# A change to a kernel

A Trainium2 kernel in Tile. Each change is traced through the code before it is run; then its result is given, and at the end why.

## The inputs

From the reference program:

~~~python
D_MODEL = 1024
BATCH = 1
SEQ = 256
DEPTH = 2
N_EVEN = (DEPTH + 1) // 2
N_ODD = DEPTH // 2
RMS_EPS = 1e-6
GDN_HEADS = 4
GDN_DK = 128
GDN_DV = 128
GDN_QK_W = GDN_HEADS * GDN_DK
GDN_V_W = GDN_HEADS * GDN_DV
GDN_CONV = 4
GDN_CHUNK = 64
POOL_WINDOWS = (2, 4, 8, 16)
POOL_GROUPS = len(POOL_WINDOWS)
POOL_GROUP_W = 128
POOL_W = POOL_GROUPS * POOL_GROUP_W
EVEN_QKV = 2 * GDN_QK_W + GDN_V_W
EVEN_IN = EVEN_QKV + GDN_V_W + 2 * GDN_HEADS + POOL_W
EVEN_OUT = GDN_V_W + POOL_W
DIL_PATTERNS = ((128, 1), (512, 4), (2048, 16))
ATT_GROUPS = len(DIL_PATTERNS)
ATT_HEADS = 8
ATT_DH = 128
ATT_W = ATT_HEADS * ATT_DH
ODD_IN = ATT_GROUPS * 3 * ATT_W
ATT_BLOCK = 128
D_FF = 2816
FFN_CONV = 3
GRID_W = 64
CTX_LEN = 256
Q_BLOCK = 128
EPS = 1e-6
ROPE_THETA = 10000.0
A_HEADS = 6
A_KV_HEADS = 2
A_GROUP = A_HEADS // A_KV_HEADS
A_HEAD_DIM = 128
A_Q_WIDTH = A_HEADS * A_HEAD_DIM
A_KV_WIDTH = A_KV_HEADS * A_HEAD_DIM
B_GROUPS = 4
B_GROUP_DIM = 64
C_HEADS = 8
C_QK_DIM = 64
def setup_inputs(seed=0):
    out = dict(first_inputs(seed))
    for name, value in second_inputs(seed + 1).items():
        if name != "x":
            out[name + "_2"] = value
    return out
def setup_inputs(seed=0):
    import zlib
    import numpy as np
    out = dict(_drawn_inputs(seed))
    spreads = {}
    factors = {'norm_mix': 4.188,
     'norm_ffn': 3.589,
     'gdn_norm': 7.6,
     'att_q_norm': 8.0,
     'att_k_norm': 8.0,
     'ffn_conv_b': 8.0,
     'c_lambda_q2_2': 8.0,
     'c_lambda_k2_2': 8.0,
     'b_ada_2': 3.149,
     'a_q_gain_2': 8.0,
     'a_k_gain_2': 8.0,
     'b_gain_2': 4.051,
     'w_group_2': 3.149,
     'b_group_2': 8.0,
     'w_router_2': 3.728,
     'b_router_2': 7.594,
     'w_gate_2': 2.824}
    for name, (base, spread) in spreads.items():
        noise = np.random.default_rng([zlib.crc32(name.encode()), seed]).standard_normal(out[name].shape)
        drawn = base * np.exp(spread * noise) if base else spread * noise
        out[name] = jnp.asarray(drawn.astype(out[name].dtype))
    for name, factor in factors.items():
        out[name] = (out[name] * factor).astype(out[name].dtype)
    return out
~~~

## The kernel

This version passes the check below. Parts that the changes do not touch are left out, as marked.

~~~python
import math
from contextlib import ExitStack
import numpy as np
import concourse.bass as bass
import concourse.tile as tile
from concourse import mybir
from concourse._compat import with_exitstack
F32 = mybir.dt.float32
F32R = mybir.dt.float32r
I32 = mybir.dt.int32
AF = mybir.ActivationFunctionType
ALU = mybir.AluOpType
# ... lines 13 to 15 left out
P = 128
D = 1024
KT = 8
T = 256
NE = 16
FENCE = 0
LATER = 200
MORE = 3
PARTS = 2
# ... lines 25 to 31 left out
def _vec_layout():
    cols, at = {}, 0
# ... lines 34 to 47 left out
def _layout(parts):
    out, at = {}, 0
# ... lines 50 to 53 left out
def _rope_consts(dim):
    rows, grid = T // 64, 64
    row = np.broadcast_to(np.arange(rows, dtype=np.float32)[:, None], (rows, grid)).reshape(-1)
    col = np.broadcast_to(np.arange(grid, dtype=np.float32)[None, :], (rows, grid)).reshape(-1)
    half = dim // 2
# ... lines 59 to 62 left out
    for s, pos in ((0, row), (1, col)):
        ang = (pos[:, None] * inv).astype(np.float32)
        for h in range(2):
            at = s * half + h * q
# ... lines 67 to 88 left out
        same = (i[:, None] // (2 * b)) == (i[None, :] // (2 * b))
# ... lines 90 to 176 left out
        for n, kt, nk, cw in (("w_gate_2", 4, 2, 512), ("w_up_2", 4, 2, 512), ("w_down_2", 2, 2, 1024)):
# ... lines 178 to 182 left out
def kernel_body(ctx: ExitStack, tc: tile.TileContext, a: dict, out: bass.AP, dbg: dict):
    nc = tc.nc
    s_, g_, t_ = nc.scalar, nc.gpsimd, nc.tensor
    class Fenced:
        def __init__(self, eng):
            self.eng, self.last, self.bb, self.left = eng, None, None, 0
        def __getattr__(self, name):
            f = getattr(self.eng, name)
            def call(*args, **kw):
                r = f(*args, **kw)
                if self.left and self.bb is nc.cur_bb:
                    self.left -= 1
                    tc.add_manual_dep(r.ins, self.last.name,
# ... lines 196 to 199 left out
        def fence(self, r, n):
            self.last, self.bb, self.left = r.ins, nc.cur_bb, n
    v_ = Fenced(nc.vector)
    q_ = Fenced(nc.sync)
    cp = ctx.enter_context(tc.tile_pool(name="cp", bufs=1))
    sm = ctx.enter_context(tc.tile_pool(name="sm", bufs=4))
    ps = ctx.enter_context(tc.tile_pool(name="ps", bufs=3, space=PSUM))
    dr = ctx.enter_context(tc.tile_pool(name="dr", bufs=1, space=DRAM))
    uid = [0]
    def nm(s):
        uid[0] += 1
        return f"{s}_{uid[0]}"
    def psum(tag="acc"):
        return ps.tile([P, 512], F32, tag=tag, name=nm(tag), bufs={"acc": 2, "sc": 2, "tr": 4}[tag])
# ... lines 214 to 221 left out
    C = {k: kb[:, s:e] for k, (s, e) in lay.items()}
    V = {k: vec[:, s:e] for k, (s, e) in VEC.items()}
    ident = C["ident"]
# ... lines 225 to 234 left out
    W = {"raw": ctx.enter_context(tc.tile_pool(name="wr", bufs=4)),
         "hi": ctx.enter_context(tc.tile_pool(name="wh", bufs=3))}
    ada_pool = ExitStack()
    W["ada0"] = ada_pool.enter_context(tc.tile_pool(name="ada_p", bufs=1, side="right"))
    turn = [0]
    def load_raw(src, pool="raw"):
        e = src.shape[-1]
        if pool == "raw" and MORE and "more" in W:
            turn[0] += 1
            pool = "more" if turn[0] % (4 + MORE) < MORE else "raw"
        raw = W[pool].tile([P, 2048], F32, tag="raw", name=nm("raw"))
        W["last"] = q_.dma_start(raw[:, :e], src)
        return raw, e
    def load_late(dst, src):
        r = nc.sync.dma_start(dst, src)
        tc.add_manual_dep(r.ins, W["last"].ins.name,
                          mybir.DependencyInfo(mybir.DependencyClass.NoSync, mybir.DependencyReason.DATA),
                          reason="in the order of use")
    def split(re, pool="hi"):
        raw, e = re
        hi = W[pool].tile([P, 2048], F32R, tag="hi", name=nm("hi"))
        lo = W[pool].tile([P, 2048], F32R, tag="lo", name=nm("lo"))
        for i in range(PARTS):
            sl = slice(i * e // PARTS, (i + 1) * e // PARTS)
            s_.copy(hi[:, sl], raw[:, sl])
            v_.tensor_tensor(lo[:, sl], raw[:, sl], hi[:, sl].bitcast(F32), op=ALU.subtract)
# ... lines 261 to 276 stand in the diff
            return r
    ws_ = Stream()
    fetch = ws_.get
    def split_small(pool, name, src, n):
        raw = pool.tile([P, n], F32, name=nm(name))
        load_late(raw, src)
        hi = pool.tile([P, n], F32R, name=nm(name + "h"))
        lo = pool.tile([P, n], F32R, name=nm(name + "l"))
        s_.copy(hi, raw)
        v_.tensor_tensor(lo, raw, hi.bitcast(F32), op=ALU.subtract)
        return hi, lo
    def mm3(o, lh, ll, rh, rl, first, last):
        t_.matmul(o, lh, rh, start=first, stop=False)
        t_.matmul(o, lh, rl, start=False, stop=False)
        t_.matmul(o, ll, rh, start=False, stop=last)
    def block_fm(o, wh, wl, b, cw, kt, xh, xl, k0=0, first=True, last=True,
                 order=None):
        wh3 = wh.rearrange("p (k c) -> p k c", c=cw)
        wl3 = wl.rearrange("p (k c) -> p k c", c=cw)
        for i, k in enumerate(order or range(kt)):
            mm3(o, wh3[:, k, b * P:(b + 1) * P], wl3[:, k, b * P:(b + 1) * P], xh[:, k0 + k, :], xl[:, k0 + k, :],
                first and i == 0, last and i == kt - 1)
    def bcast_cols(o, col):
        t_.transpose(o, col.to_broadcast([P, P]), ident)
# ... lines 301 to 305 left out
    class Ada:
        def __init__(self, src, bias, vecs, need):
            self.src, self.bias, self.vecs, self.need = src, bias, vecs, need
            self.mods = [cp.tile([P, 48], F32, name=nm("mods")) for _ in vecs]
            self.at = 0
            self.rows = None
            self.pending = []
        def make_rows(self):
            self.rows = [W[f"ada{i}"].tile([P, D], F32, tag=f"row{i}", name=nm("row")) for i in range(len(self.vecs))]
            for vec_, row in zip(self.vecs, self.rows):
                for k4 in range(0, KT, 4):
                    pt = psum("tr")
                    for k in range(4):
                        bcast_cols(pt[:, k * P:(k + 1) * P], vec_[:, k4 + k:k4 + k + 1])
                    s_.copy(row[:, k4 * P:(k4 + 4) * P], pt)
        def flush(self):
            for i, sl in self.pending:
                v_.tensor_tensor(self.mods[i][:, sl], self.mods[i][:, sl], self.bias[:, sl], op=ALU.add)
            self.pending = []
        def step(self):
            if self.at >= 24:
                self.flush()
                return False
            if self.rows is None:
                self.make_rows()
            raw = load_raw(self.src[self.at])[0].rearrange("p (b d) -> p b d", b=2)
            act = [i for i in range(len(self.vecs)) if self.at < self.need[i]]
            for b in range(2):
                m = 2 * self.at + b
                w = raw[:, b, :]
                for i in act:
                    col = self.mods[i][:, m:m + 1]
                    if i == 0:
                        o = w if len(act) == 1 else W["ada1"].tile([P, D], F32, tag="junk", name=nm("junk"))
# ... lines 340 to 357 left out
    def pump_until(i, at=24):
# ... lines 359 to 366 left out
        def add(self, g):
            self.gens.append(g)
# ... lines 369 to 379 left out
    side = Side()
    def mod(i, which, c):
        return adas[i].mods[which][:, c * 8:(c + 1) * 8]
    def one_plus(sc, gain=None):
# ... lines 384 to 395 left out
        v_.tensor_scalar(vv, src, scale, eps, op0=ALU.mult, op1=ALU.add)
# ... lines 397 to 399 left out
        v_.tensor_tensor(tt, y, y, op=ALU.mult)
        v_.tensor_tensor(tt, tt, hh, op=ALU.mult)
        v_.scalar_tensor_tensor(y, tt, 1.5, y, op0=ALU.add, op1=ALU.mult)
        v_.tensor_tensor(tt, y, y, op=ALU.mult)
        v_.tensor_tensor(tt, tt, vv, op=ALU.mult)
        v_.tensor_scalar(pp, tt, 0.375, -1.25, op0=ALU.mult, op1=ALU.add)
        v_.tensor_tensor(tt, tt, pp, op=ALU.mult)
# ... lines 407 to 409 left out
    nq = ctx.enter_context(tc.tile_pool(name="nq", bufs=3))
    class Norm:
        def __init__(self, x):
            self.x, self.st, self.row = x, psum("tr"), None
        def feed(self, k):
            sq = nq.tile([P, T], F32, tag="sq" if k % 2 else "ntmp", name=nm("sq"))
            s_.activation(sq, self.x[:, k, :], AF.Square)
            for tb in range(2):
                t_.matmul(self.st[:, tb:tb + 1], sq[:, tb * P:(tb + 1) * P], ones[:, 0:1], start=(k + tb == 0),
# ... lines 419 to 424 left out
        def finish(self):
            y = rsqrt(self.st[:, 0:2], 2, 1.0 / D, 1e-6)
# ... lines 427 to 435 left out
    def norm_mod(nrm, A, B, hh, hl):
        row = nrm.finish().row
        tmps = {}
        for k in range(KT + 1):
# ... lines 440 to 443 left out
            if k > 0:
                v_.scalar_tensor_tensor(hl[:, k - 1, :], tmps.pop(k - 1), B[:, k - 1:k], hh[:, k - 1, :].bitcast(F32),
                                        op0=ALU.add, op1=ALU.subtract)
    def hilo(hi, lo, src):
        s_.copy(hi, src)
        v_.tensor_tensor(lo, src, hi.bitcast(F32), op=ALU.subtract)
    def proj_add(cat_h, cat_l, streams, each=None, order=None):
        nt = cat_h.shape[-1]
        for j in range(4):
            wh, wl = fetch()
            for b in range(2):
                o = psum("sc" if b else "acc")
                block_fm(o[:, :nt], wh, wl, b, 256, KT, cat_h, cat_l, order=order)
# ... lines 457 to 463 left out
    ws_.add(*[a["ev_in"][j] for j in range(10)], *[a["ev_out"][j] for j in range(4)])
    def add_ffn(l):
        ws_.add(*[a[f"up{l}"][j] for j in range(22)], *[a[f"down{l}"][j] for j in range(16)])
    add_ffn(0)
    for h in range(8):
        ws_.add(*[a["od_qk"][3 * h + j] for j in range(3)], *[a["od_v"][2 * h + j] for j in range(2)])
    ws_.add(*[a["od_out"][j] for j in range(4)])
    add_ffn(1)
# ... lines 472 to 486 stand in the diff
    for what, j in O2:
        ws_.add(a["o2_" + what][j])
    ws_.add(*[a["o2_out"][j] for j in range(4)])
    add_moe(1, STATIC[1])
    def where(tag):
        print("ADA", tag, [q.at for q in adas])
    bst = ExitStack()
    bap = bst.enter_context(tc.tile_pool(name="bap", bufs=1, side="right"))
# ... lines 495 to 501 left out
    with ExitStack() as st:
        eo = st.enter_context(tc.tile_pool(name="eo", bufs=1))
# ... lines 504 to 507 left out
        ep = st3.enter_context(tc.tile_pool(name="ep", bufs=1))
# ... lines 509 to 520 left out
        def gates():
            o = psum("sc")
            for k in range(KT):
                mm3(o[:8, :T], bah[:, k * 8:(k + 1) * 8], bal[:, k * 8:(k + 1) * 8], hh[:, k, :], hl[:, k, :], k == 0,
# ... lines 525 to 527 left out
            pt = psum("tr")
            for tb in range(2):
                t_.transpose(pt[:, tb * 8:tb * 8 + 8], baF[:, tb * P:(tb + 1) * P], ident[:8, :8])
            yield
            ba = ep.tile([P, 2, 8], F32, name="ba")
            v_.tensor_copy(ba.rearrange("p a b -> p (a b)"), pt[:, :16])
            s_.activation(beta, ba[:, :, 0:4], AF.Exp, scale=-1.0)
# ... lines 535 to 538 left out
            s_.activation(sp, sp, AF.Exp, scale=-1.0)
# ... lines 540 to 548 left out
            pt = psum("tr")
# ... lines 550 to 574 left out
        def w2k(name, tag, bufs=1):
# ... lines 576 to 590 left out
        def gdn():
# ... lines 592 to 661 left out
            pt = tr4(lambda h: qkv[:, 4 + h, 0:P])
# ... lines 663 to 682 left out
            for h2 in range(0, 4, 2):
                ob = psum("tr")
# ... lines 685 to 692 left out
        for j in range(10):
            wh, wl = fetch()
# ... lines 695 to 733 left out
        pt = psum("tr")
# ... lines 735 to 740 left out
        for g in range(0, 4, 2):
# ... lines 742 to 744 left out
            for i in range(2):
                sc, oi = V["pool_scale"][:, g + i:g + i + 1], o[:, i * T:(i + 1) * T]
# ... lines 747 to 762 left out
    W["ada1"] = ada_pool.enter_context(tc.tile_pool(name="ada_q", bufs=1, side="right"))
    where("mix0")
    dump("x_mix0", xT.rearrange("p k t -> p (k t)"))
    def ffn(l, nrm, ups, downs, each=None):
        with ExitStack() as st:
            fp = st.enter_context(tc.tile_pool(name=f"fp{l}", bufs=1))
            ah = fp.tile([P, 22, T], F32R, name=f"f_ah{l}")
            al = fp.tile([P, 22, T], F32R, name=f"f_al{l}")
# ... lines 771 to 776 left out
            for j in range(22):
                wh, wl = fetch()
# ... lines 779 to 796 left out
                at = fp.tile([P, T], F32, tag="at", name=nm("at"), bufs=2)
# ... lines 798 to 802 left out
            for m in range(8):
                o = psum()
                for half in range(2):
                    wh, wl = fetch()
# ... lines 807 to 815 left out
    with ExitStack() as st:
        op_ = st.enter_context(tc.tile_pool(name="odp", bufs=1))
# ... lines 818 to 827 left out
        def attend(h, qk, vv, stp):
# ... lines 829 to 848 left out
            def soft(qb, sps):
                nk = (qb + 1) * P
                sc = op_.tile([P, 3, T], F32, tag="s_sc", name=nm("sc"), bufs=2)[:, :, :nk]
# ... lines 852 to 879 left out
            def store(qb, oT):
                sl = slice(qb * P, (qb + 1) * P)
# ... lines 882 to 898 left out
        for h in range(8):
# ... lines 900 to 902 left out
            for j in range(3):
                wh, wl = fetch()
# ... lines 905 to 917 left out
            for i in range(2):
                wh, wl = fetch()
                w3h = wh.rearrange("p (k c) -> p k c", c=384)
                w3l = wl.rearrange("p (k c) -> p k c", c=384)
                for tb in range(2):
                    for k in range(4):
                        kt = i * 4 + k
# ... lines 925 to 930 left out
            side.drain()
            side.add(attend(h, qk, vv, stp))
        side.drain()
# ... lines 934 to 940 left out
    hp = cst.enter_context(tc.tile_pool(name="e2x", bufs=1, side="right"))
# ... lines 942 to 948 left out
    with ExitStack() as st:
        qp = st.enter_context(tc.tile_pool(name="e2p", bufs=1))
        cat = qp.tile([P, KT, 2 * T], F32, name="q_cat")
        hp = cst.enter_context(tc.tile_pool(name="e2h", bufs=1, side="right"))
# ... lines 953 to 955 left out
        hp = st2.enter_context(tc.tile_pool(name="e2k", bufs=1))
# ... lines 957 to 964 left out
        def w2k(name):
            return hp.tile([P, 2 * T], F32, tag="w2k", name=nm(name), bufs=4)
# ... lines 967 to 971 left out
        def head_raw(o, gain, hg):
# ... lines 973 to 975 left out
            pt = psum("tr")
# ... lines 977 to 1038 left out
        def unit(h, hg, rq, blocks):
# ... lines 1040 to 1052 left out
            for i in range(n):
                s_.activation(pe[:, i * nk:(i + 1) * nk], sp_[:, i * nk:(i + 1) * nk], AF.Exp,
                              scale=rq[:, tb0 + i:tb0 + i + 1], bias=mx[:, i:i + 1], accum_out=ls[:, i:i + 1])
# ... lines 1056 to 1073 left out
        def tok_proj(evac):
            wh, wl = fetch()
            w3h = wh.rearrange("p (k c) -> p k c", c=256)
            w3l = wl.rearrange("p (k c) -> p k c", c=256)
            for tb in (2, 3, 0, 1):
                xh, xl = (hhc, hlc) if tb > 1 else (hhl, hll)
                o = psum()
                tsl = slice(tb % 2 * P, (tb % 2 + 1) * P)
                for kt in range(KT):
                    mm3(o[:, :256], xh[:, kt, tsl], xl[:, kt, tsl], w3h[:, kt, :], w3l[:, kt, :], kt == 0, kt == 7)
                evac(tb, o[:, :256])
                side.tick(2)
        side.width = 4
        wh, wl = fetch()
        for b in range(2):
            o = project(wh, wl, b)
            side.add(keys(b, o))
            side.tick()
        tok_proj(lambda tb, o: s_.copy(vt[:, tb, :], o))
        pump(E2P[0])
        for j in range(3):
            wh, wl = fetch()
            for b in range(2):
                o = project(wh, wl, b)
                side.tick(3)
                side.add(query(2 * j + b, o))
                side.tick(3)
            pump(E2P[1])
            if j == 1:
                tok_proj(lambda tb, o: s_.copy(gf[:, :, tb, :], o.rearrange("p (m c) -> p m c", m=2)))
                side.add(fourier())
                pump(E2P[2])
        cst.close()
        qp = cst.enter_context(tc.tile_pool(name="e2c", bufs=1, side="right"))
        cath = qp.tile([P, KT, 2 * T], F32R, name="q_cath")
        catl = qp.tile([P, KT, 2 * T], F32R, name="q_catl")
        side.drain()
        st2.close()
        order = (0, 1, 2, 3, 6, 7, 4, 5)
        for k in order:
            hilo(cath[:, k, :], catl[:, k, :], cat[:, k, :])
        nrmx, nrmc = Norm(xT), Norm(ctxT)
        pump_until(2, 12)
        proj_add(cath, catl, [(xT, mod(2, 0, 2), 0, nrmx), (ctxT, mod(2, 1, 2), T, nrmc)],
                 each=lambda j: pump(E2P[3]), order=order)
        cst.close()
# ... lines 1120 to 1122 left out
    ada_pool.close()
    dump("x_mix2", xT.rearrange("p k t -> p (k t)"))
    dump("c_mix2", ctxT.rearrange("p k t -> p (k t)"))
    def moe(l, streams):
        n_static = STATIC[l]
        nt = T * len(streams)
        TB = nt // P
        NT = TB * NE
        NV = 2 * TB - 1
        hrows = dr.tile([nt, D], F32, name=f"hrows{l}")
        yrows = dr.tile([2 * nt, D], F32, name=f"yrows{l}")
        more = ExitStack()
        if MORE:
            W["more"] = more.enter_context(tc.tile_pool(name=f"wm{l}", bufs=MORE, side="right"))
        ms = ExitStack()
        mp = ms.enter_context(tc.tile_pool(name=f"mp{l}", bufs=1))
        idx = mp.tile([P, 2, NE], I32, name=f"idx{l}")
        gate = mp.tile([P, NE], F32, name=f"gate{l}")
        oidx = mp.tile([P, 2, NV], I32, name=f"oidx{l}")
# ... lines 1142 to 1147 stand in the diff
        def gather(dst, col):
# ... lines 1149 to 1154 stand in the diff
            ra = ra_.enter_context(tc.tile_pool(name=f"ra{l}", bufs=1))
            rw = ra.tile([P, KT, 20], F32, name=f"rw{l}")
            nc.scalar.dma_start(rw.rearrange("p k c -> p (k c)"), a[f"router{l}"])
            lt = psum()
            h32s = []
            for nrm, A, B, g in streams:
                nrm.finish()
            for i, (nrm, A, B, g) in enumerate(streams):
                h32 = ra.tile([P, KT, T], F32, tag="h32", name=nm("h32"), bufs=len(streams))
                h32s.append(h32)
# ... lines 1165 to 1168 left out
            ls = ra.tile([20, nt], F32, name=f"ls{l}")
            s_.copy(ls, lt[:20, :nt])
            lp = psum()
            for b in range(TB):
                t_.transpose(lp[:, b * 20:(b + 1) * 20], ls[:, b * P:(b + 1) * P], ident[:20, :20])
            for b in range(TB):
                with tc.high_priority(offset=-LATER):
                    h32, tb = h32s[b // 2], b % 2
                    hr = ra.tile([P, D], F32, tag="hr", name=nm("hr"), bufs=TB)
                    for k4 in range(0, KT, 4):
                        tr = psum("sc" if k4 else "tr")
                        for k in range(k4, k4 + 4):
                            t_.transpose(tr[:, (k - k4) * P:(k - k4 + 1) * P], h32[:, k, tb * P:(tb + 1) * P], ident)
                        s_.copy(hr[:, k4 * P:(k4 + 4) * P], tr)
                    nc.scalar.dma_start(hrows[b * P:(b + 1) * P, :], hr)
            ra_.close()
# ... lines 1185 to 1193 left out
            for k in range(2):
                v_.tensor_scalar(wq[:, 0, k], C["tok"][:, :TB], -NONE, None, op0=ALU.add)
                v_.tensor_scalar(wq[:, 1, k], C["tok"][:, :TB], 2.0, k - NONE, op0=ALU.mult, op1=ALU.add)
            lg = t3("lg", 20)
            tt(lg, lp[:, :TB * 20].rearrange("p (a b) -> p a b", a=TB),
               V["rbias"][:, None, l * 20:(l + 1) * 20].to_broadcast([P, TB, 20]), ALU.add)
            def first_hot(vals, n, iota, m, oh):
                v_.tensor_reduce(m, vals, AX.X, ALU.max)
                eq = t3("eq", n)
                tt(eq, vals, ext(m, n), ALU.is_equal)
                io = iota[:, None, :].to_broadcast([P, TB, n])
# ... lines 1205 to 1207 left out
                tt(oh, io, ext(f, n), ALU.is_equal)
            gm, goh = t2("gm"), t3("goh", 4)
            first_hot(lg[:, :, 0:4], 4, C["iota4"], gm, goh)
# ... lines 1211 to 1215 left out
            oh2 = rp.tile([P, 2, TB, NE], F32, name=f"oh{l}")
            m1, m2 = t2("m1"), t2("m2")
            first_hot(em, 16, C["iota16"], m1, oh2[:, 0])
            em2 = t3("em2", 16)
            v_.scalar_tensor_tensor(em2, oh2[:, 0], -2.0 * BIG, em, op0=ALU.mult, op1=ALU.add)
            first_hot(em2, 16, C["iota16"], m2, oh2[:, 1])
# ... lines 1222 to 1224 left out
            NB = TB * NE
            As2 = As.rearrange("p a e -> p (a e)")
            t_.matmul(pre[:, :NB], C["striu"], As2, start=True, stop=True)
            t_.matmul(pre[:, NB:2 * NB], ones, As2, start=True, stop=True)
            ge = t3("ge", 4)
            tt(ge, lg[:, :, 0:4], ext(gm, 4), ALU.subtract)
            s_.activation(ge, ge, AF.Exp)
            w1, w2 = wq[:, 2, 0], wq[:, 2, 1]
            tt(w2, m2, m1, ALU.subtract)
# ... lines 1234 to 1242 left out
            qq = rp.tile([P, 2 * TB, 3, NE], F32, name=f"qq{l}")
            for i in range(3):
                tt(qq[:, :, i, :], ohs, ext(wqs[:, i], NE), ALU.mult)
            tot = pre[:, NB:2 * NB].rearrange("p (a e) -> p a e", a=TB)
            cu = rp.tile([P, TB + 1, NE], F32, name=f"cu{l}")
# ... lines 1248 to 1250 left out
            rank = t3("rank", NE)
            tt(rank, pre[:, :NB].rearrange("p (a e) -> p a e", a=TB), cu[:, :TB], ALU.add)
            tmp = rp.tile([P, 2, TB, NE], F32, name=f"tmp{l}")
            tt(tmp, oh2, rank[:, None].to_broadcast([P, 2, TB, NE]), ALU.mult)
            rk = rp.tile([P, 2 * TB], F32, name=f"rk{l}")
            v_.tensor_reduce(rk, tmp.rearrange("p k t e -> p (k t) e"), AX.X, ALU.add)
            def table(place, q, n):
                pk = rp.tile([P, 2 * TB, P], F32, tag="pk", name=nm("pk"))
                tt(pk, C["iota"][:, None, :].to_broadcast([P, 2 * TB, P]), ext(place, P), ALU.is_equal)
                pt = psum("sc")[:, :n]
                for i in range(2 * TB):
                    t_.matmul(pt, pk[:, i, :], q[:, i], start=(i == 0), stop=(i == 2 * TB - 1))
                return pt
# ... lines 1264 to 1271 stand in the diff
            v_.tensor_copy(novi, nov)
            v_.tensor_scalar(novi, novi, 7, None, op0=ALU.arith_shift_right)
            v_.tensor_copy(nov, novi)
            cum = nov
            for s in (1, 2, 4, 8):
                nx = rp.tile([P, NE], F32, name=nm("cum"))
                v_.tensor_copy(nx[:, :s], cum[:, :s])
                tt(nx[:, s:], cum[:, s:], cum[:, :NE - s], ALU.add)
                cum = nx
            v_.tensor_scalar(ntot, cum[:, NE - 1:NE], float(n_static), None, op0=ALU.max)
            pos = rp.tile([P, TB - 1, NE], F32, name=f"pos{l}")
            for c in range(1, TB):
                ok = rp.tile([P, NE], F32, name=nm("ok"))
                v_.tensor_scalar(ok, nov, float(c), 1000.0, op0=ALU.is_lt, op1=ALU.mult)
                tt(ok, ok, cum, ALU.add)
                tt(ok, ok, nov, ALU.subtract)
                v_.tensor_scalar(pos[:, c - 1, :], ok, float(c - 1), None, op0=ALU.add)
# ... lines 1289 to 1294 left out
            nov_n = (TB - 1) * NE
            sel = rp.tile([P, 2 * TB, TB - 1, NE], F32, name=f"sel{l}")
            for c in range(1, TB):
                oc = rp.tile([P, 2 * TB], F32, name=nm("oc"))
                v_.tensor_scalar(oc, ck, float(c), None, op0=ALU.is_equal)
                tt(sel[:, :, c - 1, :], ohs, ext(oc, NE), ALU.mult)
# ... lines 1301 to 1304 left out
            pt = table(rm, qo.rearrange("p a i n -> p a (i n)"), 3 * nov_n)
            tab = rp.tile([P, 4, nov_n], F32, name=f"tab{l}")
            v_.tensor_copy(tab[:, 0:3].rearrange("p a n -> p (a n)"), pt)
            v_.tensor_scalar(tab[:, 3].rearrange("p (c e) -> p c e", e=NE),
                             C["iota16"][:, None, :].to_broadcast([P, TB - 1, NE]), 16.0, None, op0=ALU.add)
            otab = rp.tile([P, 4, NV], F32, name=f"otab{l}")
            pos3 = pos.rearrange("p c e -> p (c e)")[:, None, :].to_broadcast([P, 4, nov_n])
            for j in range(NV):
                pick = rp.tile([P, 4, nov_n], F32, tag="pick", name=nm("pick"), bufs=2)
                v_.scalar_tensor_tensor(pick, pos3, float(j), tab, op0=ALU.is_equal, op1=ALU.mult)
                v_.tensor_reduce(otab[:, :, j], pick, AX.X, ALU.add)
            v_.tensor_scalar(oidx, otab[:, 0:2, :], NONE, None, op0=ALU.add)
            v_.tensor_copy(ogate, otab[:, 2, :])
            v_.tensor_copy(oexp, otab[:, 3, :])
        xs_ = ExitStack()
        wx = xs_.enter_context(tc.tile_pool(name=f"wx{l}", bufs=1))
        wo_ = ExitStack()
        wk = wo_.enter_context(tc.tile_pool(name=f"wk{l}", bufs=1, side="right"))
        def transpose_in(xg):
            xh = wx.tile([P, KT, P], F32R, tag="xh", name=nm("xh"), bufs=2)
            xl = wx.tile([P, KT, P], F32R, tag="xl", name=nm("xl"), bufs=2)
            for k4 in range(0, KT, 4):
                tr = psum("tr")
                for k in range(k4, k4 + 4):
                    t_.transpose(tr[:, (k - k4) * P:(k - k4 + 1) * P], xg[:, k * P:(k + 1) * P], ident)
                sl = slice(k4, k4 + 4)
                hilo(xh[:, sl, :].rearrange("p a b -> p (a b)"), xl[:, sl, :].rearrange("p a b -> p (a b)"), tr)
            return xh, xl
        def up_proj(xin, get):
            o = psum()
            for i in range(2):
                w = get()
                w3h = w[0].rearrange("p (k c) -> p k c", c=512)
                w3l = w[1].rearrange("p (k c) -> p k c", c=512)
                for k in range(4):
                    kt = 4 * i + k
                    mm3(o, xin[0][:, kt, :], xin[1][:, kt, :], w3h[:, k, :], w3l[:, k, :], kt == 0, kt == 7)
            return o
        def act_in(pg, pu):
            sg = wk.tile([P, 512], F32, tag="sg", name=nm("sg"), bufs=2)
            s_.activation(sg, pg, AF.Silu)
            v_.tensor_tensor(sg, pu, sg, op=ALU.mult)
            return sg
        def act_t(sg):
            tr = psum("tr")
            for k in range(4):
                t_.transpose(tr[:, k * P:(k + 1) * P], sg[:, k * P:(k + 1) * P], ident)
            ah = wk.tile([P, 4, P], F32R, tag="ah", name=nm("ah"), bufs=2)
# ... lines 1353 to 1360 stand in the diff
                w3h = w[0].rearrange("p (k c) -> p k c", c=1024)
                w3l = w[1].rearrange("p (k c) -> p k c", c=1024)
                for half in range(2):
                    c0 = half * 512
                    for k in range(2):
# ... lines 1366 to 1375 stand in the diff
        def late_src(j):
            regs = []
            def src(i):
                if not regs:
                    regs.append(nc.sync.value_load(oexp[0:1, j:j + 1], min_val=0, max_val=NE - 1))
                return dyn_src(regs[0])(i)
            return src
        tiles = [dict(g=idx[:, 0, e:e + 1], s=idx[:, 1, e:e + 1], w=gate[:, e:e + 1]) for e in range(NE)]
# ... lines 1384 to 1394 stand in the diff
                p["act"] = act_t(p["sg"])
# ... lines 1396 to 1435 stand in the diff
        out_norms = []
# ... lines 1437 to 1453 stand in the diff
                      (nrmc, one_plus(mod(2, 1, 4)), mod(2, 1, 3), mod(2, 1, 5))])
# ... lines 1455 to 1464 stand in the diff
        norm_mod(nrmc, one_plus(mod(3, 1, 1)), mod(3, 1, 0), hh[:, :, T:], hl[:, :, T:])
        small = dp.tile([P, 6], F32, name="small")
        lam2, el, nlam, hg = small[:, 0:2], small[:, 2:4], small[:, 4:5], small[:, 5:6]
        lv = V["lam"].rearrange("p (a b) -> p a b", b=2)
        v_.tensor_tensor(lam2, lv[:, :, 0], lv[:, :, 1], op=ALU.mult)
        pt = psum("tr")
        t_.matmul(pt[:, 0:2], ones, lam2, start=True, stop=True)
        s_.activation(el, pt[:, 0:2], AF.Exp)
        v_.scalar_tensor_tensor(nlam, el[:, 1:2], LAM_INIT, el[:, 0:1], op0=ALU.subtract, op1=ALU.subtract)
        v_.tensor_scalar(hg, V["head_gain"], 1.0 - LAM_INIT, None, op0=ALU.mult)
        vt = dp.tile([P, 4, D], F32, name="o_v")
        qks = dp.tile([P, 8, 3 * T], F32, name="o_qk")
        done = [0] * 8
        turns = [0]
        def attend(h):
# ... lines 1480 to 1484 left out
            u = dp.tile([P, 2 * T], F32, tag="pe0", name=nm("ru"), bufs=3)
# ... lines 1486 to 1490 left out
            oS = dp.tile([P, 2, P], F32, tag="oS", name=nm("oS"), bufs=3)
            for qb in range(2):
                side.add(unit(h, qb, qk, oS))
        def unit(h, qb, qk, oS):
            while not ready[min(h // 2, 2)]:
# ... lines 1496 to 1498 left out
            for m in range(2):
                sp_ = psum(("sc", "tr")[turns[0] % 2])
                r0 = 64 * m
                t_.matmul(sp_, qk[r0:r0 + 64, qb * P:(qb + 1) * P], qk[r0:r0 + 64, T:], start=True, stop=True)
                sps.append(sp_)
# ... lines 1504 to 1506 left out
            pes = [dp.tile([P, 512], F32, tag=f"pe{m}", name=nm("pe"), bufs=3 - m) for m in range(2)]
# ... lines 1508 to 1510 left out
            for m in range(2):
                s_.activation(pes[m], sps[m], AF.Exp, scale=0.125, bias=mx[:, m:m + 1], accum_out=ls[:, m:m + 1])
# ... lines 1513 to 1518 left out
            for kb_ in range(4):
                t_.transpose(tr[:, kb_ * P:(kb_ + 1) * P], pes[0][:, kb_ * P:(kb_ + 1) * P], ident)
            pT = dp.tile([P, 4, P], F32, tag="pT3", name=nm("pT"), bufs=PT3)
            s_.copy(pT.rearrange("p a b -> p (a b)"), tr)
            yield
            while not ready[h // 2]:
# ... lines 1525 to 1529 left out
            done[h] += 1
            if done[h] == 2:
                side.add(finish(h, qk, oS))
        def finish(h, qk, oS):
            sq = dp.tile([P, 2, P], F32, tag="osq", name=nm("osq"), bufs=1)
# ... lines 1535 to 1546 left out
            for qb in range(2):
                v_.tensor_scalar(oS[:, qb, :], oS[:, qb, :], fin[:, qb:qb + 1], None, op0=ALU.mult)
                t_.transpose(o[:, qb * P:(qb + 1) * P], oS[:, qb, :], ident)
            s_.activation(qk[:, :T], o[:, :T], AF.Copy, scale=hg)
        side.width = 4
        ready = [False] * 4
        for what, j in O2:
            wh, wl = fetch()
            if what == "v":
                w3h = wh.rearrange("p (k c) -> p k c", c=256)
                w3l = wl.rearrange("p (k c) -> p k c", c=256)
                for tb in range(4):
                    o = psum()
                    tsl = slice(tb * P, (tb + 1) * P)
                    for kt in range(KT):
                        mm3(o[:, :256], hh[:, kt, tsl], hl[:, kt, tsl], w3h[:, kt, :], w3l[:, kt, :], kt == 0, kt == 7)
                    s_.copy(vt[:, tb, j * 256:(j + 1) * 256], o[:, :256])
                    side.tick(O2T[0])
                ready[j] = True
                continue
            for b in range(2):
                o = psum()
                if what == "q":
                    block_fm(o[:, :T], wh, wl, b, 256, KT, hh[:, :, :T], hl[:, :, :T])
                    s_.copy(qks[:, 2 * j + b, :T], o[:, :T])
                else:
                    block_fm(o, wh, wl, b, 256, KT, hh, hl)
                    s_.copy(qks[:, 2 * j + b, T:], o)
# ... lines 1575 to 1581 stand in the diff
        for h in range(8):
            hilo(cath[:, h, :], catl[:, h, :], qks[:, h, :T])
        nrm = Norm(xT)
        proj_add(cath, catl, [(xT, mod(3, 0, 2), 0, nrm)])
        hst.close()
    dump("x_mix3", xT.rearrange("p k t -> p (k t)"))
    nrm, = moe(1, [(nrm, one_plus(mod(3, 0, 4)), mod(3, 0, 3), mod(3, 0, 5))])
    row = nrm.finish().row
    for k in range(KT):
        v_.scalar_tensor_tensor(xT[:, k, :], xT[:, k, :], V["final"][:, k:k + 1], row[:, :T], op0=ALU.mult,
                                op1=ALU.mult)
# ... lines 1593 to 1598 stand in the diff
    import concourse.tile as _tile
    nc = _bacc.Bacc("TRN2", target_bir_lowering=False, num_devices=1)
    aps = {n: nc.dram_tensor(f"in_{n}_dram", v.shape, mybir.dt.from_np(v.dtype), kind="ExternalInput").ap()
           for n, v in arrays.items()}
    o = nc.dram_tensor("out_0_dram", (P, KT * T), F32, kind="ExternalOutput").ap()
    dbg = {n: nc.dram_tensor(n, s, F32, kind="ExternalOutput").ap() for n, s in (dbg_shapes or {}).items()}
    with _tile.TileContext(nc, schedule_with_timeline_sim=True) as tc:
        kernel_body(tc, aps, o, dbg)
    return nc
def kernel(**inputs):
# ... lines 1609 to 1613 left out
    return np.ascontiguousarray(y.transpose(2, 1, 0)).reshape(1, T, D)
~~~

## The check

Each version is built for the chip and then run in the instruction-level simulator with its race detector on. The run must end, and the outputs must be finite and agree with the reference within bounds. A version can fail by a data race, a semaphore race, a deadlock, NaN or inf, wrong values, a read of memory that it has not written, or a refusal by the build. The simulator fills memory that was never written with NaN and refuses most reads of bytes that still belong to an earlier tile. Tile gives a tile its slot at its first write; tiles of one tag take their slots in the order in which the code first writes them, while other ready work may be reordered; a deadlock over slots is found when the kernel is built.

## Change 1, to the kernel above

~~~diff
--- before.py
+++ after.py
@@ -261,16 +261,24 @@
         return hi[:, :e], lo[:, :e]
     class Stream:
         def __init__(self):
-            self.seq, self.done, self.at, self.ready, self.stops = [], 0, 0, {}, []
+            self.seq, self.done, self.at, self.loaded, self.ready, self.stops = [], 0, 0, {}, {}, []
         def add(self, *srcs):
             self.seq += srcs
         def stop(self):
             self.stops.append(len(self.seq))
+        def load(self, i):
+            if i not in self.loaded:
+                src = self.seq[i]
+                self.loaded[i] = load_raw(src() if callable(src) else src)
+            return self.loaded[i]
+        def preload(self, n):
+            for i in range(self.done, self.done + n):
+                self.load(i)
         def get(self):
             end = min([s + EXTRA for s in self.stops if s > self.at] + [len(self.seq)])
             while self.done < min(self.at + 3, end):
-                src = self.seq[self.done]
-                self.ready[self.done] = split(load_raw(src() if callable(src) else src))
+                self.load(self.done)
+                self.ready[self.done] = split(self.loaded.pop(self.done))
                 self.done += 1
             r = self.ready.pop(self.at)
             self.at += 1
@@ -472,15 +480,17 @@
     ws_.add(a["e2_qk"][0], a["e2_vf"][0], a["e2_qk"][1], a["e2_qk"][2], a["e2_vf"][1], a["e2_qk"][3],
             *[a["e2_out"][j] for j in range(4)])
     dyn = {}
+    def tile_order(n_static):
+        return [*range(NE - LATE), *range(NE, NE + n_static), *range(NE - LATE, NE)]
     def add_moe(l, n_static):
-        n = NE + n_static
         def src(j, i):
             return a[f"moe{l}"][j, i] if j < NE else (lambda: dyn[(l, j - NE)](i))
-        for j in range(n + 1):
-            if j < n:
+        order = tile_order(n_static)
+        for j, p in zip(order + [None], [None] + order):
+            if j is not None:
                 ws_.add(*[src(j, i) for i in range(4)])
-            if j > 0:
-                ws_.add(*[src(j - 1, i) for i in range(4, 6)])
+            if p is not None:
+                ws_.add(*[src(p, i) for i in range(4, 6)])
     STATIC = (3, 2)
     add_moe(0, STATIC[0])
     ws_.stop()
@@ -1142,6 +1152,7 @@
         ogate = mp.tile([P, NV], F32, name=f"ogate{l}")
         oexp = mp.tile([P, NV], I32, name=f"oexp{l}")
         ntot = mp.tile([P, 1], I32, name=f"ntot{l}")
+        ltok = mp.tile([P, LATE], F32, name=f"ltok{l}")
         xgs = [mp.tile([P, D], F32, name=f"xg{l}_{i}") for i in range(4)]
         for t in xgs:
             g_.memset(t, 0.0)
@@ -1149,6 +1160,9 @@
             g_.indirect_dma_start(out=dst, out_offset=None, in_=hrows,
                                   in_offset=bass.IndirectOffsetOnAxis(ap=col, axis=0), bounds_check=nt - 1,
                                   oob_is_err=False)
+        def scatter(src, col):
+            g_.indirect_dma_start(out=yrows, out_offset=bass.IndirectOffsetOnAxis(ap=col, axis=0), in_=src,
+                                  in_offset=None, bounds_check=2 * nt - 1, oob_is_err=False)
         with ExitStack() as rs:
             rp = rs.enter_context(tc.tile_pool(name=f"rp{l}", bufs=1, side="right"))
             ra_ = ExitStack()
@@ -1264,8 +1278,11 @@
             pt = table(rk, qq.rearrange("p a i e -> p a (i e)"), 3 * NE)
             v_.tensor_scalar(idx, pt[:, :2 * NE].rearrange("p (i e) -> p i e", i=2), NONE, None, op0=ALU.add)
             v_.tensor_copy(gate, pt[:, 2 * NE:])
+            v_.tensor_scalar(ltok, pt[:, NE - LATE:NE], NONE, None, op0=ALU.add)
             for j in range(3):
                 gather(xgs[j], idx[:, 0, j:j + 1])
+            for e in range(NE - LATE, NE):
+                scatter(xgs[3], idx[:, 1, e:e + 1])
             nov = rp.tile([P, NE], F32, name=f"nov{l}")
             novi = rp.tile([P, NE], I32, name=f"novi{l}")
             v_.tensor_scalar(nov, cu[:, TB], -1.0, 0.0, op0=ALU.add, op1=ALU.max)
@@ -1353,8 +1370,7 @@
             al = wk.tile([P, 4, P], F32R, tag="al", name=nm("al"), bufs=2)
             hilo(ah.rearrange("p a b -> p (a b)"), al.rearrange("p a b -> p (a b)"), tr)
             return ah, al
-        def down_proj(act, get, gcol, scol):
-            ob = wk.tile([P, D], F32, tag="ob", name=nm("ob"), bufs=2)
+        def down_proj(act, get, gcol):
             po = [psum("sc"), psum("sc")]
             for i in range(2):
                 w = get()
@@ -1366,10 +1382,27 @@
                         kt = 2 * i + k
                         mm3(po[half], act[0][:, kt, :], act[1][:, kt, :], w3h[:, k, c0:c0 + 512],
                             w3l[:, k, c0:c0 + 512], kt == 0, kt == 3)
+            return po
+        def out_rows(po, gcol, scol):
+            ob = wk.tile([P, D], F32R, tag="ob", name=nm("ob"), bufs=2).bitcast(F32)
             for half in range(2):
                 s_.activation(ob[:, half * 512:(half + 1) * 512], po[half], AF.Copy, scale=gcol)
-            g_.indirect_dma_start(out=yrows, out_offset=bass.IndirectOffsetOnAxis(ap=scol, axis=0), in_=ob,
-                                  in_offset=None, bounds_check=2 * nt - 1, oob_is_err=False)
+            scatter(ob, scol)
+        def out_late(po, gcol, e):
+            oh = wk.tile([P, D], F32R, tag="ob", name=nm("ob"), bufs=2)
+            ol = wk.tile([P, D], F32R, tag="ol", name=nm("ol"), bufs=2)
+            for half in range(2):
+                sl = slice(half * 512, (half + 1) * 512)
+                s_.activation(oh[:, sl], po[half], AF.Copy, scale=gcol)
+                v_.scalar_tensor_tensor(ol[:, sl], po[half], gcol, oh[:, sl].bitcast(F32), op0=ALU.mult,
+                                        op1=ALU.subtract)
+            return oh, ol
+        def place_late(i):
+            at = wk.tile([P, TB, P], F32R, tag="at", name=nm("at"), bufs=LATE)
+            for tb in range(TB):
+                v_.tensor_scalar(at[:, tb, :], C["iota"], float(tb * P), ltok[:, i:i + 1], op0=ALU.add,
+                                 op1=ALU.is_equal)
+            return at.rearrange("p a b -> p (a b)")
         wsrc = a[f"moe{l}"]
         def dyn_src(reg):
             return lambda i: wsrc[bass.ds(reg, 1), i].rearrange("o p f -> (o p) f")
@@ -1384,11 +1417,48 @@
         for j in range(n_static):
             tiles.append(dict(g=oidx[:, 0, j:j + 1], s=oidx[:, 1, j:j + 1], w=ogate[:, j:j + 1]))
             dyn[(l, j)] = late_src(j)
+        order = tile_order(n_static)
+        tiles = [tiles[j] for j in order]
         n = len(tiles)
         tiles[0]["xin"] = transpose_in(xgs[0])
+        def more_tiles():
+            n_t = nc.values_load(ntot[0:1, 0:1], min_val=n_static, max_val=NV)
+            with tc.For_i(n_static, n_t, 1) as c:
+                col = wk.tile([P, 2], I32, tag="col", name=nm("col"), bufs=1)
+                gcol = wk.tile([P, 1], F32, tag="gcol", name=nm("gcol"), bufs=1)
+                g_.tensor_copy(col[:, 0:1], oidx[:, 0, bass.ds(c, 1)])
+                g_.tensor_copy(col[:, 1:2], oidx[:, 1, bass.ds(c, 1)])
+                g_.tensor_copy(gcol, ogate[:, bass.ds(c, 1)])
+                src = dyn_src(nc.sync.value_load(oexp[0:1, bass.ds(c, 1)], min_val=0, max_val=NE - 1))
+                def part(i, c0):
+                    raw = wk.tile([P, 512], F32, tag="sg", name=nm("lraw"), bufs=2)
+                    nc.sync.dma_start(raw, src(i)[:, c0:c0 + 512])
+                    w = wk.tile([P, 2, 512], F32R, tag="ol", name=nm("lw"), bufs=2)
+                    hilo(w[:, 0, :], w[:, 1, :], raw)
+                    return w[:, 0, :], w[:, 1, :]
+                def up(i0):
+                    o = psum()
+                    for kt in range(KT):
+                        wh, wl = part(i0 + kt // 4, kt % 4 * 512)
+                        mm3(o, xin[0][:, kt, :], xin[1][:, kt, :], wh, wl, kt == 0, kt == 7)
+                    return o
+                gather(xgs[3], col[:, 0:1])
+                xin = transpose_in(xgs[3])
+                pg, pu = up(0), up(2)
+                ah, al = act_t(act_in(pg, pu))
+                po = [psum("sc"), psum("sc")]
+                for kt in range(4):
+                    for half in range(2):
+                        wh, wl = part(4 + kt // 2, kt % 2 * 1024 + half * 512)
+                        mm3(po[half], ah[:, kt, :], al[:, kt, :], wh, wl, kt == 0, kt == 3)
+                out_rows(po, gcol, col[:, 1:2])
+        late = []
         for j in range(n + 1):
             t = tiles[j] if j < n else None
             p = tiles[j - 1] if j > 0 else None
+            if j == LOOP_AT:
+                ws_.preload(4 + MORE)
+                more_tiles()
             if t is not None:
                 pg = up_proj(t["xin"], fetch)
             if p is not None:
@@ -1396,40 +1466,22 @@
             if t is not None:
                 pu = up_proj(t["xin"], fetch)
                 t["sg"] = act_in(pg, pu)
-                if j + 3 < n:
-                    gather(xgs[(j + 3) % 4], tiles[j + 3]["g"])
+                if 3 <= j + 2 < n:
+                    gather(xgs[(j + 2) % 4], tiles[j + 2]["g"])
                 if j + 1 < n:
                     tiles[j + 1]["xin"] = transpose_in(xgs[(j + 1) % 4])
             if p is not None:
-                down_proj(p["act"], fetch, p["w"], p["s"])
-        W.pop("more", None)
-        wo_.close()
-        more.close()
-        wk = xs_.enter_context(tc.tile_pool(name=f"wz{l}", bufs=1, side="right"))
-        W["loop"] = xs_.enter_context(tc.tile_pool(name=f"lp{l}", bufs=1))
-        n_t = nc.values_load(ntot[0:1, 0:1], min_val=n_static, max_val=NV)
-        with tc.For_i(n_static, n_t, 1) as c:
-            col = wk.tile([P, 2], I32, tag="col", name=nm("col"), bufs=1)
-            gcol = wk.tile([P, 1], F32, tag="gcol", name=nm("gcol"), bufs=1)
-            g_.tensor_copy(col[:, 0:1], oidx[:, 0, bass.ds(c, 1)])
-            g_.tensor_copy(col[:, 1:2], oidx[:, 1, bass.ds(c, 1)])
-            g_.tensor_copy(gcol, ogate[:, bass.ds(c, 1)])
-            src = dyn_src(nc.sync.value_load(oexp[0:1, bass.ds(c, 1)], min_val=0, max_val=NE - 1))
-            order = iter(range(6))
-            def get():
-                return split(load_raw(src(next(order)), "loop"), "loop")
-            gather(xgs[3], col[:, 0:1])
-            xin = transpose_in(xgs[3])
-            pg = up_proj(xin, get)
-            pu = up_proj(xin, get)
-            down_proj(act_t(act_in(pg, pu)), get, gcol, col[:, 1:2])
-        xs_.close()
-        wk = ms.enter_context(tc.tile_pool(name=f"yk{l}", bufs=1))
+                po = down_proj(p["act"], fetch, p["w"])
+                if j - 1 < n - LATE:
+                    out_rows(po, p["w"], p["s"])
+                else:
+                    i = j - 1 - (n - LATE)
+                    late.append((*out_late(po, p["w"], i), place_late(i)))
         yys = []
         for b in range(TB):
-            yys.append(wk.tile([P, 2, D], F32, name=nm("yy")))
-            r = nc.sync.dma_start(yys[b], yrows[2 * b * P:2 * (b + 1) * P, :].rearrange("(t k) d -> t k d", k=2))
-        q_.fence(r, 8)
+            yys.append(load_raw(yrows[2 * b * P:2 * (b + 1) * P, :].rearrange("(t k) d -> t (k d)", k=2))[0]
+                       .rearrange("p (k d) -> p k d", k=2))
+        q_.fence(W["last"], 8)
         for b in range(TB):
             eng = g_ if b > 1 else v_
             eng.tensor_tensor(yys[b][:, 0, :], yys[b][:, 0, :], yys[b][:, 1, :], op=ALU.add)
@@ -1437,17 +1489,33 @@
         for i, (nrm, A, B, g) in enumerate(streams):
             x = nrm.x
             new = Norm(x)
-            for k2 in range(0, KT, 2):
-                o = psum("sc" if k2 % 4 else "acc").rearrange("p (a b t) -> p a b t", a=2, b=2)
+            banks = [psum(("acc", "tr", "sc")[(k + i) // 2]).rearrange("p (k t) -> p k t", k=2) for k in range(4)]
+            for b, o in enumerate(banks):
                 for k in range(2):
+                    d = slice((2 * b + k) * P, (2 * b + k + 1) * P)
                     for tb in range(2):
-                        t_.transpose(o[:, k, tb, :], yys[2 * i + tb][:, 0, (k2 + k) * P:(k2 + k + 1) * P], ident)
+                        t_.matmul(o[:, k, tb * P:(tb + 1) * P], yys[2 * i + tb][:, 0, d], ident, start=(k + tb == 0),
+                                  stop=False)
+                    for oh, ol, at in late[:-1]:
+                        t_.matmul(o[:, k, :], oh[:, d], at[:, i * T:(i + 1) * T], start=False, stop=False)
+                        t_.matmul(o[:, k, :], ol[:, d], at[:, i * T:(i + 1) * T], start=False, stop=False)
+            oh, ol, at = late[-1]
+            for b, o in enumerate(banks):
                 for k in range(2):
-                    kk_ = k2 + k
-                    v_.scalar_tensor_tensor(x[:, kk_, :], o[:, k].rearrange("p b t -> p (b t)"), g[:, kk_:kk_ + 1],
-                                            x[:, kk_, :], op0=ALU.mult, op1=ALU.add)
+                    kk_ = 2 * b + k
+                    d = slice(kk_ * P, (kk_ + 1) * P)
+                    t_.matmul(o[:, k, :], oh[:, d], at[:, i * T:(i + 1) * T], start=False, stop=False)
+                    t_.matmul(o[:, k, :], ol[:, d], at[:, i * T:(i + 1) * T], start=False, stop=(k == 1))
+                for k in range(2):
+                    kk_ = 2 * b + k
+                    v_.scalar_tensor_tensor(x[:, kk_, :], o[:, k, :], g[:, kk_:kk_ + 1], x[:, kk_, :], op0=ALU.mult,
+                                            op1=ALU.add)
                     new.feed(kk_)
             out_norms.append(new)
+        W.pop("more", None)
+        wo_.close()
+        more.close()
+        xs_.close()
         ms.close()
         return out_norms
     nrmx, nrmc = moe(0, [(nrmx, one_plus(mod(2, 0, 4)), mod(2, 0, 3), mod(2, 0, 5)),
@@ -1455,10 +1523,10 @@
     dump("x_moe0", xT.rearrange("p k t -> p (k t)"))
     dump("c_moe0", ctxT.rearrange("p k t -> p (k t)"))
     with ExitStack() as st:
-        dp = st.enter_context(tc.tile_pool(name="o2k", bufs=1))
+        dp = st.enter_context(tc.tile_pool(name="o2k", bufs=1, side="right"))
         K = load_consts(dp, "k_odd", _OCONSTS)
         hst = ExitStack()
-        hp = hst.enter_context(tc.tile_pool(name="o2h", bufs=1, side="right"))
+        hp = hst.enter_context(tc.tile_pool(name="o2h", bufs=1))
         hh = hp.tile([P, KT, 2 * T], F32R, name="o_hh")
         hl = hp.tile([P, KT, 2 * T], F32R, name="o_hl")
         norm_mod(nrmx, one_plus(mod(3, 0, 1)), mod(3, 0, 0), hh[:, :, :T], hl[:, :, :T])
@@ -1575,7 +1643,7 @@
                     side.add(attend(2 * j + b))
                 side.tick(O2T[1])
         hst.close()
-        hp = hst.enter_context(tc.tile_pool(name="o2c", bufs=1, side="right"))
+        hp = hst.enter_context(tc.tile_pool(name="o2c", bufs=1))
         cath = hp.tile([P, KT, T], F32R, name="o_cath")
         catl = hp.tile([P, KT, T], F32R, name="o_catl")
         side.drain()
@@ -1593,6 +1661,8 @@
         if k % 2:
             nc.sync.dma_start(out[:, (k - 1) * T:(k + 1) * T], xT[:, k - 1:k + 1, :].rearrange("p k t -> p (k t)"))
 NONE = 4096.0
+LATE = 2
+LOOP_AT = 1
 GDN_SCALE = 128.0 ** -0.5
 def build(arrays, dbg_shapes=None):
     import concourse.bacc as _bacc
~~~

### Trace

1. The hunks in order.
   - `Stream` gains `loaded`, `load` and `preload`; it touches tag "raw" in the pools `wr` (4) and `wm` (3).
   - `tile_order` puts experts 14 and 15 after the static overflow tiles; `add_moe` follows it.
   - `ltok` [P, 2] is added in `mp`. `scatter` becomes a helper. Two scatters of `xgs[3]` go to `yrows`.
   - `down_proj` is divided into `down_proj`, `out_rows`, `out_late` and `place_late`; tags "ob" and "ol" (2 each) and "at" (2).
   - The dynamic loop moves to j == 1 and uses `wk` tags "sg" and "ol"; the gather goes from j+3 to j+2.
   - The pools `wz`, `lp` and `yk` go away; `yys` come from `load_raw`.
   - The combine uses four PSUM banks per stream, identity matmuls and one-hot matmuls of the late tiles. The pools close afterwards.
   - `o2k` goes to the right side, `o2h` and `o2c` to the left. `LATE = 2`, `LOOP_AT = 1`.

2. Stream order. `add_moe` adds four pieces of the next tile, then two of the previous one. The tile loop fetches 2 for `pg`, 2 for `pu`, then 2 for `down_proj`. Both walk `tile_order`: 0..13, 16.., 14, 15. The last trip (j = n) adds only the two down pieces and fetches only those. The orders agree.

3. Preload. At j == 1 four pieces have been fetched; the fourth `get` (at = 3) ran `done` to 6. `preload(7)` loads pieces 6..12, all of static experts, so no `dyn` source is called early. Does it need more than seven raw slots? `turn % 7 < 3` gives, over any seven consecutive loads, exactly three "more" and four "raw", and pieces 0..5 already have their `split` in the code before them. Piece 13 goes to the pool of piece 6, whose split comes just before that load. `self.loaded.pop(self.done)` keeps the tables consistent. No slot cycle.

4. Loop slots at j == 1. Live then: tile 0's `sg`, tile 1's `xh`/`xl`, two prefetched hi/lo pairs and seven raws.
   - "sg" has 2 slots, one held by tile 0. Can the loop live on one? Each `lraw` is read by `hilo` and then dead. After 16 of them `act_in` takes the slot, `act_t` reads it, and the 8 later `lraw` follow. No two need to live together, so one free slot suffices.
   - "xh"/"xl" have 2: tile 1 holds one, the loop's `xin` takes the other; tile 0's were consumed by its `up_proj`.
   - "ol" [P, 2, 512] is the same size as [P, D], 2 slots, with no late tile alive.
   - PSUM "acc" 2: `pg` and `pu`; tile 0's were read by `act_in`. "sc" 2: `po`. Tile 0's down comes after.
   The weight slices: up piece `i0 + kt // 4`, column `kt % 4 * 512`, matches the "(k c)", c=512 layout; down piece `4 + kt // 2`, column `kt % 2 * 1024 + half * 512`, matches c=1024. `start` at kt 0 and `stop` at the last kt, each in its own bank.

5. `xgs`. Tiles 0, 1 and 2 are gathered beforehand. j = 0 gathers nothing, as `3 <= j + 2` fails. The loop at j = 1 uses `xgs[3]`, and afterwards tile 3 is gathered into it. j = 2 gathers tile 4 into `xgs[0]`, whose transposes were written before j = 0. Tile j+1 is transposed at j after its gather at j-1. Rows out of bounds keep older finite data.

6. The zero scatter. `xgs[3]` is memset to 0 and the scatters precede any gather into it, so zeros go to the late experts' rows. Could a gather overwrite the source first? It writes the same tile, a write-after-read that Tile tracks; the `yrows` writes are likewise ordered on one DRAM tile. Is each row of `yrows` written? Experts 0..13 by `out_rows`, 14 and 15 by zeros, overflow by static tiles and the loop, and the rows of an expert's overflow differ from those of its first 128. Nothing is left unwritten.

7. `ltok`. `pt[:, NE - LATE:NE]` is the token column (i = 0) of experts 14 and 15, the same bank that `idx` reads. Plus `NONE` it gives the token number, or 4096 for an empty slot. `place_late` compares `iota + tb * 128`, at most 511, so empty slots match nothing. Late index `i = j - 1 - (n - LATE)` is 0 for tile 14 and 1 for 15. The scalars are one immediate and one F32 [P, 1] pointer. Legal and right.

8. `out_late`. ACT writes `oh = po * gcol`; DVE writes the remainder from one PSUM input and one SBUF input, both starting at partition 0. That satisfies the single-PSUM-input rule of the Trainium skill's page "PSUM — Partial Sum Buffer". ACT and DVE read the same bank, but Tile serialises two engines on one bank. Tag "ob" has two slots: the earlier `out_rows` tiles free theirs once their scatter has read them, then the two `oh` hold both to the end. The F32 bitcast in `out_rows` leaves size and bytes alone; the matmul operands `oh`, `ol` and `at` are all written as F32R.

9. Combine bits. A bank is [P, 2, 256] F32, 2 KiB. The first matmul, k = 0 and tb = 0, has `start=True` and clears the whole bank's bits; (0, 1), (1, 0) and (1, 1) find clear bits and overwrite; the late products accumulate on set bits. No second `start` comes. That is the `first_mm`-once idiom of that same page. The final `stop` falls only on k = 1, after everything; the page says `last_mm` has no effect and a synchronised read is allowed. Shapes: stationary [slot, 128 d], moving [slot, 256 tokens], output [d, tokens]; columns `i * T` select the stream as `hrows` does.

10. PSUM slots in the combine. Stream 0: (k+0)//2 gives acc, acc, tr, tr; `Norm` takes one more tr: 3 of 4. Stream 1: acc, tr, tr, sc, plus its own Norm; tr then holds two Norms and two banks, 4 of 4, once stream 0's two banks have been read. Those reads depend on nothing of stream 1. Tile 15's `po` in sc, `pu` in acc and transposes in tr are first written earlier. No cycle.

11. `yys`. "(t k) d -> t (k d)" merges contiguous axes and gives 2048 columns, so the full raw tile is written. Four loads fit the seven slots; earlier raws are already split. The loads read `yrows` after all scatters by DRAM dependence. `q_.fence(W["last"], 8)` uses an object whose `.ins` `load_late` already uses.

12. Pools. The right side is more, then rs (closed), then wk; the closing order `wo_`, `more` is LIFO, then `xs_` and `ms` on the left. In O2 the right holds `dp` and the left `hp`; each nests. `wk` grows by about 12 KiB ("ol" 8, "at" 4) while `more` is live; the old loop and `yk` pools are gone. The constant pools are left out, so the total cannot be formed.

13. Weighing. No certain fault was found. What remains open is space in left-out pools, and the loop crossed with seven preloads outstanding, whose semaphores Tile generates. The riskiest new access is the loop's use of "sg" while tile 0's `sg` lives; one free slot is enough because `hilo(w[:, 0, :], w[:, 1, :], raw)` ends each `lraw` before the next. The forecast is a pass.

Verdict before the run: it passes the check (chance of passing: 75 in 100).

### Result

The version deadlocked.

~~~text
DeadlockException: Deadlock detected!
Tile raw_1951_13191 (needed by I-13192, InstDMACopy from kernel.py::192) is waiting for a slot of tag 'raw' of pool 'wm0' (bufs=3); all of that tag's slots are held by raw_1845_12690, raw_1846_12692, raw_1847_12694.
Tile lraw_1857_12760 (needed by I-12714, BassTileLoopBlock from kernel.py::1426) is waiting for a slot of tag 'sg' of pool 'wk0' (bufs=2); only 1 of that tag's slots is held (by sg_1838_12667), but this control-flow block can't start until as many are free as its body uses.
Tile hi_1916_12992 (needed by I-12994, InstTensorCopy from kernel.py::259) is waiting for a slot of tag 'hi' of pool 'wh' (bufs=3); all of that tag's slots are held by hi_1833_12629, hi_1836_12649, hi_1914_12974.
Tile raw_1948_13171 (needed by I-13172, InstDMACopy from kernel.py::192) is waiting for a slot of tag 'raw' of pool 'wr' (bufs=4); all of that tag's slots are held by raw_1844_12688, raw_1848_12696, raw_1849_12698, raw_1941_13141.
If the tiles on a line above must be live at the same time, raise bufs= for their tag or give some of them another tag.
  line 1681, in kernel: nc = build(arrays)
  line 1675, in build: with _tile.TileContext(nc, schedule_with_timeline_sim=True) as tc:
~~~

## Trying a fix

The third line of the message names the fault: `lraw` of `BassTileLoopBlock` waits for tag "sg" of `wk0`, bufs=2, with one slot held by `sg_1838`. The body writes `lraw` with `bufs=2` and the result of `act_in` under that tag, so the block starts only with both slots free. `sg_1838` is tile 0's, and its reader `act_t(p["sg"])` is written after `more_tiles()`. That reader writes tags "tr" and "ah", which the loop also writes, earlier in the code, so it cannot go first. The "raw" and "hi" lines are weights queued behind this. Putting `more_tiles()` at `LOOP_AT` before `act_t` set it off. A repair can release tile 0's `sg` before the loop; reading it earlier does so without added space.

~~~diff
--- before.py
+++ after.py
@@ -1458,9 +1458,10 @@
             p = tiles[j - 1] if j > 0 else None
             if j == LOOP_AT:
+                p["act"] = act_t(p["sg"])
                 ws_.preload(4 + MORE)
                 more_tiles()
             if t is not None:
                 pg = up_proj(t["xin"], fetch)
-            if p is not None:
+            if p is not None and j != LOOP_AT:
                 p["act"] = act_t(p["sg"])
             if t is not None:
~~~

With `act_t` of tile 0 written before the loop, both "sg" slots are free at its start. Tile 0's `ah` and `al` stay live across it, leaving one slot of two for the body, which writes each once; tile 1's `xh` and `xl` leave one likewise. "ol", "acc" and "sc" are wholly free, and "tr" is free once read. No space is added. A second fault in the combine, hidden until now, is the main risk, but the slot counts favour a pass. Chance of passing: 82 in 100.

The patched version passed the check.

The pass confirms that with tile 0's `act_t` ahead of the loop both layers build and run with all seven preloads and the late tiles kept. The patch cures the fault and adds no order beyond it; it gives up letting tile 1's `pg` matmuls precede tile 0's transposes in that trip. The release that the try makes is one way and not the only one: by the message's count another tag for the loop's `lraw` could also let the block start, untested. The patched version was not run on a chip.

## Why change 1 failed

The rule that decides the case comes from the message: a control-flow block starts only when, for each tag whose tiles in the body are all first written there, as many slots are free as its body uses. Here the body's 25 tiles of tag "sg" use both slots of the tag; that they could take turns on one slot does not lower the count to one. Before the change these lines were safe because the loop came after the last tile, with `wo_` closed and a fresh pool `wz` opened, so no "sg" slot was held at its entry.

On a chip. The build stops while the instructions are being ordered, so no program exists and nothing reaches a chip.

The trace in hindsight. Step 4 went wrong. It saw that tile 0 held one "sg" slot, asked whether the loop could live on the other, and answered "No two need to live together, so one free slot suffices." That counts slots inside the body, as for straight-line code; it never asks when the block as a whole may start, nor where tile 0's slot is released. The block's entry rule was known only from the message, but the position of the last reader of `sg` behind the loop should already have kept the question open.

Step 13 repeated the same closure as its main reason. Step 3's "No slot cycle" stands for the preloads, since the patched version keeps them and passes. Its remark that the split of piece 6 comes just before the load of piece 13 is off: the seven splits of pieces 6 to 12 all come before that load.

To carry over. When a runtime loop is moved among software-pipelined tiles and shares their pool tags, count for each tag the slots that its body uses against those free at entry, and check that every holder whose slot the body needs has its last reader written before the loop, or free to run ahead of it. A reader that must first write a tile of a tag which the loop also writes, earlier in the code, is not free to do so.
